# A change to a kernel

A Trainium2 kernel in Tile for eight cores. Each change is traced through the code before it is run; then its result is given, and at the end why.

## The reference

~~~python
import jax, jax.numpy as jnp
from jax import lax
import numpy as np
D_MODEL = 1024
BATCH = 1
SEQ = 1024
DEPTH = 1
GRID_W = 64
D_MIX = D_MODEL
D_CONV = D_MIX // 2
D_ATTN = D_MIX - D_CONV
HEAD_DIM = 64
N_HEADS = D_ATTN // HEAD_DIM
CONV_WIDTH = 31
NA_ROWS = 8
NA_COLS = 16
D_FF = -(-8 * D_MODEL // (3 * 256)) * 256
D_IN = 2 * D_CONV + 3 * D_ATTN
EPS = 1e-6
kernel_name = "hybrid_conformer_conv_neighbourhood_attn_block"
def rms_norm(x, g):
    xf = x.astype(jnp.float32)
    y = xf * lax.rsqrt(jnp.mean(xf * xf, axis=-1, keepdims=True) + EPS)
    return (y * g.astype(jnp.float32)).astype(x.dtype)
def layer_norm(x, g, b):
    xf = x.astype(jnp.float32)
    mu = jnp.mean(xf, axis=-1, keepdims=True)
    xc = xf - mu
    y = xc * lax.rsqrt(jnp.mean(xc * xc, axis=-1, keepdims=True) + EPS)
    return (y * g.astype(jnp.float32) + b.astype(jnp.float32)).astype(x.dtype)
def conformer_conv(a, gate, dw_kernel, dw_bias, ln_g, ln_b):
    u = a * jax.nn.sigmoid(gate)
    pad = CONV_WIDTH // 2
    y = lax.conv_general_dilated(
        u, dw_kernel[:, None, :], window_strides=(1,), padding=[(pad, pad)],
        dimension_numbers=("NWC", "WIO", "NWC"), feature_group_count=u.shape[-1])
    y = y + dw_bias
    y = layer_norm(y, ln_g, ln_b)
    return jax.nn.silu(y)
def neighbourhood_attention(q, k, v, rpb):
    B, S, H, Dh = q.shape
    rows = S // GRID_W
    kh = min(NA_ROWS, rows)
    kw = NA_COLS
    qg = q.reshape(B, rows, GRID_W, H, Dh)
    kg = k.reshape(B, rows, GRID_W, H, Dh)
    vg = v.reshape(B, rows, GRID_W, H, Dh)
    cols = jnp.arange(GRID_W)
    col_start = jnp.clip(cols - kw // 2, 0, GRID_W - kw)
    col_idx = col_start[:, None] + jnp.arange(kw)[None, :]
    col_bias_idx = col_idx - cols[:, None] + (NA_COLS - 1)
    scale = Dh ** -0.5
    def row_block(r):
        row_start = jnp.clip(r - kh // 2, 0, rows - kh)
        q_r = lax.dynamic_index_in_dim(qg, r, axis=1, keepdims=False)
        k_rows = lax.dynamic_slice_in_dim(kg, row_start, kh, axis=1)
        v_rows = lax.dynamic_slice_in_dim(vg, row_start, kh, axis=1)
        k_win = k_rows[:, :, col_idx]
        v_win = v_rows[:, :, col_idx]
        s = jnp.einsum("bqhd,brqchd->bhqrc", q_r, k_win,
                       preferred_element_type=jnp.float32) * scale
        row_bias_idx = row_start + jnp.arange(kh) - r + (NA_ROWS - 1)
        bias = rpb[:, row_bias_idx][:, :, col_bias_idx]
        s = s + jnp.transpose(bias, (0, 2, 1, 3))[None].astype(jnp.float32)
        p = jax.nn.softmax(s, axis=(-2, -1))
        return jnp.einsum("bhqrc,brqchd->bqhd", p.astype(v_win.dtype), v_win)
    out = lax.map(row_block, jnp.arange(rows))
    return jnp.moveaxis(out, 0, 1).reshape(B, S, H * Dh)
def setup_float32(seed: int = 0) -> dict:
    key = jax.random.key(0)
    ks = jax.random.split(key, 16)
    f32 = jnp.float32
    n = lambda k, shape, s: (jax.random.normal(k, shape, f32) * s).astype(f32)
    return {
        "x": n(ks[0], (BATCH, SEQ, D_MODEL), 1.0),
        "norm1_g": 1.0 + n(ks[1], (DEPTH, D_MODEL), 0.02),
        "w_in": n(ks[2], (DEPTH, D_MODEL, D_IN), D_MODEL ** -0.5),
        "q_norm_g": 1.0 + n(ks[3], (DEPTH, HEAD_DIM), 0.02),
        "k_norm_g": 1.0 + n(ks[4], (DEPTH, HEAD_DIM), 0.02),
        "rpb": n(ks[5], (DEPTH, N_HEADS, 2 * NA_ROWS - 1, 2 * NA_COLS - 1), 0.1),
        "dw_kernel": n(ks[6], (DEPTH, CONV_WIDTH, D_CONV), CONV_WIDTH ** -0.5),
        "dw_bias": n(ks[7], (DEPTH, D_CONV), 0.02),
        "conv_ln_g": 1.0 + n(ks[8], (DEPTH, D_CONV), 0.02),
        "conv_ln_b": n(ks[9], (DEPTH, D_CONV), 0.02),
        "w_out": n(ks[10], (DEPTH, D_MIX, D_MODEL), D_MIX ** -0.5),
        "norm2_g": 1.0 + n(ks[11], (DEPTH, D_MODEL), 0.02),
        "w_gate": n(ks[12], (DEPTH, D_MODEL, D_FF), D_MODEL ** -0.5),
        "w_up": n(ks[13], (DEPTH, D_MODEL, D_FF), D_MODEL ** -0.5),
        "w_down": n(ks[14], (DEPTH, D_FF, D_MODEL), D_FF ** -0.5),
    }
def reference_float32(x, norm1_g, w_in, q_norm_g, k_norm_g, rpb, dw_kernel, dw_bias,
              conv_ln_g, conv_ln_b, w_out, norm2_g, w_gate, w_up, w_down):
    B, S, _ = x.shape
    splits = [D_CONV, 2 * D_CONV, 2 * D_CONV + D_ATTN, 2 * D_CONV + 2 * D_ATTN]
    for l in range(DEPTH):
        h = rms_norm(x, norm1_g[l])
        z = h @ w_in[l]
        a, gate, q, k, v = jnp.split(z, splits, axis=-1)
        conv_out = conformer_conv(a, gate, dw_kernel[l], dw_bias[l],
                                  conv_ln_g[l], conv_ln_b[l])
        q = rms_norm(q.reshape(B, S, N_HEADS, HEAD_DIM), q_norm_g[l])
        k = rms_norm(k.reshape(B, S, N_HEADS, HEAD_DIM), k_norm_g[l])
        v = v.reshape(B, S, N_HEADS, HEAD_DIM)
        attn_out = neighbourhood_attention(q, k, v, rpb[l])
        mix = jnp.concatenate([conv_out, attn_out], axis=-1)
        x = x + mix @ w_out[l]
        h = rms_norm(x, norm2_g[l])
        x = x + (jax.nn.silu(h @ w_gate[l]) * (h @ w_up[l])) @ w_down[l]
    return x
_drawn_inputs = setup_float32
def setup_float32(seed=0):
    import zlib
    import numpy as np
    out = dict(_drawn_inputs(seed))
    spreads = {}
    factors = {'norm1_g': 5.151,
     'q_norm_g': 8.0,
     'k_norm_g': 8.0,
     'rpb': 5.783,
     'dw_bias': 11.391,
     'conv_ln_g': 19.796,
     'conv_ln_b': 19.197,
     'norm2_g': 4.093}
    for name, (base, spread) in spreads.items():
        noise = np.random.default_rng([zlib.crc32(name.encode()), seed]).standard_normal(out[name].shape)
        drawn = base * np.exp(spread * noise) if base else spread * noise
        out[name] = __import__('jax').numpy.asarray(drawn.astype(out[name].dtype))
    for name, factor in factors.items():
        out[name] = (out[name] * factor).astype(out[name].dtype)
    return out
def setup_inputs():
    return {k: jnp.asarray(v).astype(jnp.bfloat16) for k, v in setup_float32(0).items()}
def reference(**inputs):
    out = reference_float32(**{k: v.astype(jnp.float32) for k, v in inputs.items()})
    return jax.tree.map(lambda v: v.astype(jnp.bfloat16), out)
~~~

## The kernel

This version passes the check below.

~~~python
import re
import ml_dtypes
import numpy as np
import concourse.bass as bass
from concourse import mybir
from concourse.libnrt import (
    PhysicalAddress,
    get_dma_mask_from_physical,
    logical_to_physical_core_id,
)
G = [list(range(8))]
BF = mybir.dt.bfloat16
F32 = mybir.dt.float32
ACT = mybir.ActivationFunctionType
ALU = mybir.AluOpType
AX = mybir.AxisListType
POOL = mybir.EngineType.Pool
SP = mybir.EngineType.SP
AE = mybir.EngineType.Activation
EPS = 1e-6
NEG = -1e30
def input_shard_spec():
    every = ("core_a", "core_b", "hbm")
    return {
        "rpb": (None, every, None, None),
        "dw_kernel": (None, None, every),
        "dw_bias": (None, every),
        "w_gate": (None, None, "hbm"),
        "w_up": (None, None, "hbm"),
        "w_down": (None, None, "hbm"),
    }
def phys(arm, r):
    lg = arm.logical
    return logical_to_physical_core_id(lg - lg % 8 + r, arm.node_id_4 & 1, trn_type="TRN2")
def route(arm, r):
    dst = phys(arm, r)
    pa = PhysicalAddress.from_phys(dst, node_id=arm.node_id_4)
    return dict(
        pid=pa.pnc,
        routing_id=arm.pa.rid,
        dma_engine_mask=get_dma_mask_from_physical(arm.pa.phys, dst),
    )
def n_inc(arm, src, dst):
    return bin(get_dma_mask_from_physical(phys(arm, src), phys(arm, dst))).count("1")
def bc(ap, dims):
    return bass.AP(tensor=ap.tensor, offset=ap.offset, ap=[list(ap.ap[0])] + [list(d) for d in dims])
ORDER = (
    "zqk1_0:P zag0_0:P zag1_0:P zag0_1:P zag1_1:P zqk1_1:P zag0_2:P zqk1_2:P zag1_2:P zag1_3:P tg1:A "
    "zag0_3:P zqk1_3:P tg0:A U1:D qsq1:A zqk0_0:P U0:D zqk0_1:P loadL:A uc1_0:P pss1:P uc0_1:D zqk0_2:P "
    "uc0_3:P uc1_1:D uc1_2:P zqk0_3:P Ln1:A uc1_3:D zv1_0:P uc0_2:P qsq0:A zv1_1:P zv1_2:P pss0:P uc0_0:P "
    "Ex1:A cv0:P k1:D Ln0:A cv3:P Ex0:A q1:D cv1:P k0:D co3:A s7:P s5:P co0:A sb7:D zv1_3:P co1:A sb5:D "
    "cv2:P on1:A p7:A q0:D s4:P sb4:D s6:P co2:A zv0_0:P s1:P bc:P p5:A s3:P rd7:D sb1:D s2:P p4:A n7:P "
    "s0:P sb3:D zv0_1:P zv0_2:P p1:A rd5:D rd4:D zv0_3:P p3:A sb6:D pm:P rd1:D n4:P xc:D T7:P pb7:A rd3:D "
    "T4:P n5:P xq:D p6:A v7:P n3:P pb4:A sb2:D T5:P pvv:P rd6:D lnv:D on0:A T3:P n1:P sb0:D v4:P p2:A "
    "T1:P n6:D lnr:P p0:A T6:P pln:P pb5:D pb1:A rd2:D n2:P v5:P pb6:D rd0:D yc1:D v6:P n0:P v1:P pb3:A "
    "yc0:D T2:P T0:P yt1:D loadS:A pb2:D v3:P pb0:D v2:P si1:A sa1:D v0:P sa0:A xc23_0:P yt0:D xc23_1:P "
    "xc23_3:P ba:P xc23_2:P si0:A xc01_2:P xc01_0:P xc01_1:P xc01_3:P xa0:P xa1:P x2_0:D xa2:P x2_1:D "
    "tr0:P h2_0:D tr1:P xa3:P h2_1:D x2_2:D gu0:P tr2:P x2_3:D gu1:P h2_2:D tr3:P h2_3:D gu2:P gu3:P "
).split()
BANKS = (
    "zag0:1 zqk0:3 qss0:2 zv0:1 po0:1 zag1:2 zqk1:0 qss1:2 zv1:1 po1:3 s0:0 pT0:7 s1:3 pT1:1 s2:5 pT2:0 "
    "s3:4 pT3:7 s4:0 pT4:2 s5:2 pT5:4 s6:2 pT6:0 s7:0 pT7:3 pc:4 pm:4 pvv:6 pln:6 px0:7 ph0:7 px1:3 ph1:3 "
    "px2:0 ph2:0 px3:1 ph3:0 gu0:7 gu1:6 gu2:4 pw:4 pp:5 pb:6 xT0:6 xT1:7 pk:7 pR2:1 gu3:0 gu4:7 gu5:6 "
    "gu6:4 gu7:0 gu8:7 gu9:6 gu10:4 pd0:2 pd1:3 pd2:2 pd3:3 pd4:2 "
).split()
def constants():
    ident = np.eye(128, dtype=np.float32)
    p = np.arange(128)
    jbig = (p[:, None] + np.arange(248)[None, :] == 183).astype(np.float32)
    blk = (p[:, None] // 64 == p[None, :] // 64).astype(np.float32)
    i2 = (p[:, None] % 32 == np.arange(32)[None, :]).astype(np.float32)
    qr, qc = p // 8, p % 8
    st = np.clip(qr - 4, 0, 8)
    kr = np.arange(16)
    row = np.where((kr[None] >= st[:, None]) & (kr[None] < st[:, None] + 8), 0.0, NEG)
    u = np.arange(24)
    col = np.where((u[None] >= qc[:, None]) & (u[None] <= qc[:, None] + 15), 0.0, NEG)
    rest = np.concatenate([jbig, blk, i2, row, col], axis=1).astype(np.float32)
    return ident.astype(ml_dtypes.bfloat16), rest.astype(ml_dtypes.bfloat16)
def kernel(tc, ins, outs):
    nc = tc.nc
    x, w_in, out = ins["x"][0], ins["w_in"][0], outs[0][0]
    c_ident, c_rest = constants()
    d_ident = nc.inline_tensor(c_ident, name="c_ident")
    d_rest = nc.inline_tensor(c_rest, name="c_rest")
    bank_of = dict(kv.split(":") for kv in BANKS)
    with tc.sbuf_pool(name="sb", bufs=1) as sb, tc.psum_pool(name="ps", bufs=1) as ps, \
            tc.sbuf_pool(name="wk", bufs=2) as wk:
        def T(shape, dt, name):
            return sb.tile(shape, dt, name=name)
        def PS(shape, dt, name):
            return ps.tile(shape, dt, name=name, tag="b" + bank_of[name])
        ident = T([128, 128], BF, "ident")
        rest = T([128, 248 + 128 + 32 + 16 + 24], BF, "rest")
        jbig, blk1 = rest[:, 0:248], rest[:, 248:376]
        i2, rowm, colm = rest[:, 376:408], rest[:, 408:424], rest[:, 424:448]
        xown = T([128, 1024], BF, "xown")
        xt = T([128, 1024], BF, "xt")
        win = T([128, 8, 5, 64], BF, "win")
        prg = T([8, 128], BF, "prg")
        prm = T([53, 128], BF, "prm")
        prm2 = T([47, 2, 4, 32], BF, "prm2")
        f2 = T([128, 24], BF, "f2")
        wo = T([128, 8, 1024], BF, "wo")
        wg = T([128, 8, 1408], BF, "wg")
        wu = T([128, 8, 1408], BF, "wu")
        wd = T([128, 22, 512], BF, "wd")
        ho = T([128, 4, 256], BF, "ho")
        hT = [T([128, 8, 256], BF, f"hT{i}") for i in range(4)]
        mixc = T([128, 4, 128], BF, "mixc")
        mixa = T([128, 4, 128], BF, "mixa")
        x2res = T([128, 2, 512], BF, "x2res")
        h2o = T([128, 8, 128], BF, "h2o")
        h2p = T([128, 8, 128], BF, "h2p")
        rp2 = T([128, 128], F32, "rp2")
        act = T([128, 11, 256], BF, "act")
        actp = T([128, 11, 256], BF, "actp")
        fin = T([128, 8, 1024], BF, "fin")
        ACTP = [(0, 4), (4, 8), (8, 11)]
        with tc.collective(
            replica_groups=G,
            shared_outs=[hT[0][:], hT[1][:], hT[2][:], hT[3][:], mixc[:], mixa[:], x2res[:], h2p[:], rp2[:], actp[:], fin[:]],
            sems=15,
        ) as cc:
            s_c, s_a, s_h, s_x, s_r = cc.sems[0:5]
            s_act = cc.sems[5:8]
            s_f = cc.sems[8:11]
            s_z = cc.sems[11:15]
            wiv = w_in.rearrange("(k p) (g n) -> p k g n", p=128, g=5)
            def ld(o, i):
                return nc.sync.dma_start(out=o, in_=i)
            def ldw(g):
                ld(win[:, :, g, :], wiv[:, :, g, bass.ds(pid * 64, 64)])
            xv = x.rearrange("(r cb c) d -> cb r c d", r=16, cb=8)
            for arm in tc.SwitchCoreId([SP], n=128):
                ld(xt[:], xv[arm.logical % 8])
            nc.scalar.dma_start(out=ident[:], in_=d_ident[:, :])
            nc.scalar.dma_start(out=prg[:], in_=ins["norm1_g"][0].rearrange("(k p) -> k p", p=128))
            nc.scalar.preload_act_table_set("natural_log_exp_and_others")
            pid = nc.sync.partition_id()
            for g in range(4):
                ldw(g)
            par = nc.sync.snap(pid % 2)
            opar = nc.sync.snap(1 - par)
            nc.vector.memset(prm2[:], 0.0)
            nc.vector.memset(prm[:], 0.0)
            nc.vector.memset(f2[:], 0.0)
            def ldq(o, i):
                return nc.gpsimd.dma_start(out=o, in_=i)
            rp = ins["rpb"][0, 0]
            dw = ins["dw_kernel"][0]
            for g in range(2):
                ldq(prm2[8:39, g], bass.AP(tensor=dw.tensor, offset=dw.offset + 32 * g, ap=[[64, 31], [0, 4], [1, 32]]))
            ldq(rest[:], d_rest[:, :])
            ldq(f2[0:120, :], bass.AP(tensor=rp.tensor, offset=rp.offset, ap=[[31, 15], [1, 8], [1, 24]]))
            for h in range(2):
                ldq(prm[0:1, 64 * h:64 * h + 64], ins["q_norm_g" if h == 0 else "k_norm_g"][:, :])
            db = ins["dw_bias"][0]
            ld(prm[2:6, :], bass.AP(tensor=db.tensor, offset=db.offset, ap=[[16, 4], [0, 8], [1, 16]]))
            ld(prm[36:44, :], ins["norm2_g"][0].rearrange("(k p) -> k p", p=128))
            for i, nm in enumerate(("conv_ln_g", "conv_ln_b")):
                ld(prm[44 + 4 * i:48 + 4 * i, :], ins[nm][0].rearrange("(r a p) -> a r p", r=8, a=4))
            wov = ins["w_out"][0].rearrange("(h r a p) n -> h a r p n", h=2, r=8, a=4)
            def ld_wo():
                nc.gpsimd.memset(win[0:1, 0, 4, 0:2], 0.0)
                nc.gpsimd.memset(wo[0:1, :, 0:2], 0.0)
                ldw(4)
                for h in range(2):
                    for a in range(4):
                        ld(wo[:, 4 * h + a, :], wov[h, a])
                ld(xown[:], x.rearrange("(p c) d -> c p d", c=8)[bass.ds(pid, 1)].squeeze(0))
            gv = ins["w_gate"][0].rearrange("(k p) n -> p k n", p=128)
            uv = ins["w_up"][0].rearrange("(k p) n -> p k n", p=128)
            FFC = [(0, 256), (256, 640), (640, 1024), (1024, 1408)]
            def ld_ff(c):
                lo, hi = FFC[c]
                ld(wg[:, :, lo:hi], gv[:, :, lo:hi])
                ld(wu[:, :, lo:hi], uv[:, :, lo:hi])
            def ld_ff_after(c):
                lo = FFC[c][0]
                nc.gpsimd.memset(wg[0:1, 0, lo:lo + 2], 0.0)
                nc.gpsimd.memset(wu[0:1, 0, lo:lo + 2], 0.0)
                ld_ff(c)
            epsb = T([128, 1], F32, "epsb")
            nc.vector.memset(epsb[:], EPS)
            identf = T([128, 128], F32, "identf")
            mhalf = T([128, 1], F32, "mhalf")
            nc.vector.memset(mhalf[:], -0.5)
            avg = T([128, 128], BF, "avg")
            nc.vector.memset(avg[:], 1.0 / 512)
            ones_v = T([128, 8, 128], BF, "ones_v")
            nc.vector.memset(ones_v[:, :, 64:128], 1.0)
            qT = T([128, 1024], BF, "qT")
            kT = T([128, 1024], BF, "kT")
            nc.vector.memset(qT[64:128, :], 0.0)
            nc.vector.memset(kT[64:128, :], 0.0)
            U = T([128, 2, 2, 132], BF, "U")
            nc.vector.memset(U[:, :, :, 0:2], 0.0)
            nc.vector.memset(U[:, :, :, 130:132], 0.0)
            gcol = T([128, 8], F32, "gcol")
            pcol = T([128, 53], F32, "pcol")
            ssq = T([128, 2], F32, "ssq")
            rx = T([128, 1], F32, "rx")
            gq = T([128, 1], F32, "gq")
            gk = T([128, 1], F32, "gk")
            M = wd[:, 0:10, :].rearrange("p a b -> p (a b)")
            kp = T([128, 2, 44], BF, "kp")
            bedge = T([128, 3, 128], BF, "bedge")
            bint = T([128, 3, 128], BF, "bint")
            def z_mm(pz, g, h, kq):
                for kk in range(2):
                    hv = hT[kq][:, :, 128 * kk:128 * kk + 128]
                    if g == 0:
                        rhs = hv.rearrange("p b (r c) -> p r b c", r=16)[:, 8 * h:8 * h + 8]
                        dst = pz[:].rearrange("p (r b c) -> p r b c", r=8, b=8)
                    else:
                        rhs = hv[:, 4 * h:4 * h + 4]
                        dst = pz[:].rearrange("p (a b) -> p a b", a=4)
                    nc.tensor.matmul(
                        dst, lhsT=win[:, 2 * kq + kk, g:g + 2, :].rearrange("p a b -> p (a b)"), rhs=rhs,
                        start=(kq == 0 and kk == 0), stop=(kq == 3 and kk == 1))
            tile = {}
            def psum(name, shape, dt=F32):
                if name not in tile:
                    tile[name] = PS(shape, dt, name)
                return tile[name]
            srca = T([64, 8, 128], BF, "srca")
            srcc = T([128, 4, 128], BF, "srcc")
            xc = T([128, 4, 128], BF, "xc")
            xq = T([128, 4, 128], BF, "xq")
            yc = T([128, 4, 128], F32, "yc")
            cs = T([128, 4, 128], BF, "cs")
            lnv = T([128, 1], F32, "lnv")
            lnr = T([128, 1], F32, "lnr")
            x2 = T([128, 1024], BF, "x2")
            def W(shape, dt, name, tag, bufs):
                if name not in tile:
                    tile[name] = wk.tile(shape, dt, name=name, tag=tag, bufs=bufs)
                return tile[name]
            def copy(eng, dst, src):
                if eng == "A":
                    nc.scalar.activation(dst, src, ACT.Copy)
                else:
                    nc.vector.tensor_copy(out=dst, in_=src)
            def op_zag(i, e, part):
                z_mm(psum(f"zag{i}", [128, 512]), 0, i, part)
            def op_zqk(i, e, part):
                z_mm(psum(f"zqk{i}", [128, 512]), 2, i, part)
            def op_tg(i, e):
                nc.scalar.activation(W([64, 512], F32, f"tg{i}", "tg", 2)[:], tile[f"zag{i}"][64:128, :], ACT.Tanh, scale=0.5)
            def op_U(i, e):
                nc.vector.scalar_tensor_tensor(W([64, 512], BF, f"u{i}", "u", 2)[:], tile[f"tg{i}"][:], 1.0,
                                               tile[f"zag{i}"][0:64, :], ALU.add, ALU.mult)
            def op_uc(i, e, ph):
                uv = tile[f"u{i}"][:].rearrange("p (m h f) -> p f h m", h=2, f=4)
                for g in range(2):
                    (nc.gpsimd if e == "P" else nc.vector).tensor_copy(
                        out=U[32 * ph:32 * ph + 32, g, :, 2 + 64 * i:66 + 64 * i], in_=uv[32 * g:32 * g + 32, ph])
            def op_loadL(i, e):
                nc.scalar.preload_act_table_set("natural_log_exp_and_others")
            def op_loadS(i, e):
                nc.scalar.preload_act_table_set("silu_and_others")
            def op_qsq(i, e):
                nc.scalar.activation(W([128, 512], BF, f"qsq{i}", "qsq", 2)[:], tile[f"zqk{i}"][:], ACT.Square)
            def op_pss(i, e):
                nc.tensor.matmul(psum(f"qss{i}", [128, 512])[:], lhsT=blk1, rhs=tile[f"qsq{i}"][:], start=True, stop=True)
            def op_Ln(i, e):
                nc.scalar.activation(W([128, 512], F32, f"qR{i}", "f512", 2)[:], tile[f"qss{i}"][:], ACT.Ln,
                                     scale=1.0 / 64, bias=epsb[:])
            def op_Ex(i, e):
                nc.scalar.activation(tile[f"qR{i}"][:], tile[f"qR{i}"][:], ACT.Exp, scale=-0.5)
            def qk_ap(i, dst, g, lo):
                nc.vector.scalar_tensor_tensor(dst[0:64, 512 * i:512 * i + 512], tile[f"zqk{i}"][lo:lo + 64, :],
                                               g[lo:lo + 64, :], tile[f"qR{i}"][lo:lo + 64, :], ALU.mult, ALU.mult)
            def op_q(i, e):
                qk_ap(i, qT, gq, 0)
            def op_k(i, e):
                qk_ap(i, kT, gk, 64)
            def op_zv(i, e, j):
                pv = psum(f"zv{i}", [128, 4, 64])
                for k in range(8):
                    nc.tensor.matmul(pv[:, j, :], lhsT=hT[k // 2][:, 4 * i + j, 128 * (k % 2):128 * (k % 2) + 128],
                                     rhs=win[:, k, 4, :], start=(k == 0), stop=(k == 7))
            def op_on(i, e):
                copy(e, ones_v[:, 4 * i:4 * i + 4, 0:64], tile[f"zv{i}"][:])
            def op_cv(q, e):
                pc = psum("pc", [128, 4, 128])
                for d in range(10):
                    f, o = divmod(d - 4, 2)
                    nc.tensor.matmul(pc[:, q, :], lhsT=M[:, 1280 * q + 128 * d:1280 * q + 128 * d + 128],
                                     rhs=U[:, q // 2, o, 2 + f:130 + f], start=(d == 0), stop=(d == 9))
            def op_co(q, e):
                if e == "A":
                    nc.scalar.activation(srcc[:, q, :], tile["pc"][:, q, :], ACT.Identity, bias=pcol[:, 2 + q:3 + q])
                else:
                    nc.vector.tensor_scalar(srcc[:, q, :], tile["pc"][:, q, :], pcol[:, 2 + q:3 + q], None, ALU.add)
            def send(dst, src, sem, pattern, **sizes):
                inc = cc.remote_dma_broadcast_einops(dst[:], src[:], remote_sem=sem, rearrange=pattern, sizes=sizes)
                cc.wait_inc(sem, inc, acquire=[dst[:]])
            def op_bc(i, e):
                send(mixc, srcc, s_c, "R (S p) a t -> S (R p) a t", p=16)
                ld_ff_after(1)
            def op_ba(i, e):
                send(mixa, srca, s_a, "R (a p) S t -> S (R p) a t", a=4, p=16)
                ld_ff_after(2)
            def keys(j):
                lo, hi = max(j - 1, 0), min(j + 2, 8)
                return lo, hi - lo
            def op_s(j, e):
                lo, n = keys(j)
                nc.tensor.matmul(psum(f"s{j}", [128, 384])[:, 0:128 * n], lhsT=qT[:, 128 * j:128 * j + 128],
                                 rhs=kT[:, 128 * lo:128 * (lo + n)], start=True, stop=True)
            SBUFS = 3 * [("sbias", 3)] + 2 * [("tg", 2)] + 2 * [("f512", 2)] + [("sbias", 3)]
            sb_done = []
            def op_sb(j, e):
                lo, n = keys(j)
                bt = bint[:] if 0 < j < 7 else (bedge[:, 1:3] if j == 0 else bedge[:, 0:2])
                nc.vector.tensor_tensor_reduce(
                    W([128, 384], F32, f"sb{j}", *SBUFS[len(sb_done)])[:, 0:128 * n], tile[f"s{j}"][:, 0:128 * n],
                    bt.rearrange("p a b -> p (a b)"), scale=-1.0, scalar=3e38, op0=ALU.add, op1=ALU.min,
                    accum_out=W([128, 1], F32, f"nm{j}", "nm", 8)[:])
                sb_done.append(j)
            def op_p(j, e):
                n = 128 * keys(j)[1]
                nc.scalar.activation(W([128, 384], BF, f"p{j}", "p", 8)[:, 0:n], tile[f"sb{j}"][:, 0:n], ACT.Exp,
                                     bias=tile[f"nm{j}"][:], scale=-1.0, accum_out=W([128, 1], F32, f"den{j}", "den", 8)[:])
            def op_rd(j, e):
                nc.vector.reciprocal(W([128, 1], F32, f"rd{j}", "rd", 8)[:], tile[f"den{j}"][:])
            def op_n(j, e):
                pv = tile[f"p{j}"][:, 0:128 * keys(j)[1]]
                (nc.gpsimd if e == "P" else nc.vector).tensor_scalar(pv, pv, tile[f"rd{j}"][:], 1.0, ALU.mult, ALU.mult)
            def op_T(j, e):
                pt = psum(f"pT{j}", [128, 3, 128], BF)
                for b in range(keys(j)[1]):
                    nc.tensor.transpose(pt[:, b, :], tile[f"p{j}"][:, 128 * b:128 * b + 128], ident[:])
            def op_pb(j, e):
                n = keys(j)[1]
                copy(e, W([128, 3, 128], BF, f"ptb{j}", "ptb", 6)[:, 0:n], tile[f"pT{j}"][:, 0:n])
            def op_v(j, e):
                lo, n = keys(j)
                po = psum(f"po{j // 4}", [128, 4, 128])
                for b in range(n):
                    nc.tensor.matmul(po[:, j % 4, :], lhsT=ones_v[:, lo + b, :], rhs=tile[f"ptb{j}"][:, b, :],
                                     start=(b == 0), stop=(b == n - 1))
            def op_sa(i, e):
                copy(e, srca[:].rearrange("p c (r b) -> p b r c", b=8)[:, 4 * i:4 * i + 4],
                     tile[f"po{i}"][0:64].rearrange("p b (r c) -> p b r c", c=8))
            def op_pm(i, e):
                pm = psum("pm", [128, 128])
                for a in range(4):
                    nc.tensor.matmul(pm[:], lhsT=avg[:], rhs=mixc[:, a, :], start=(a == 0), stop=(a == 3))
            def op_xc(i, e):
                nc.vector.tensor_tensor(xc[:], mixc[:], bc(tile["pm"][:], [(0, 4), (1, 128)]), ALU.subtract)
            def op_xq(i, e):
                nc.vector.tensor_tensor(xq[:], xc[:], xc[:], ALU.mult)
            def op_pvv(i, e):
                pvv = psum("pvv", [128, 1])
                for a in range(4):
                    nc.tensor.matmul(pvv[:], lhsT=xq[:, a, :], rhs=avg[:, 0:1], start=(a == 0), stop=(a == 3))
            def op_lnv(i, e):
                nc.vector.tensor_scalar(lnv[:], tile["pvv"][:], EPS, None, ALU.add)
            def op_lnr(i, e):
                nc.gpsimd.tensor_tensor(lnr[:], lnv[:], mhalf[:], ALU.pow)
            def op_pln(i, e):
                nc.tensor.matmul(psum("pln", [128, 128])[:], lhsT=bc(lnr[:], [(0, 128)]), rhs=identf[:], start=True, stop=True)
            def op_yc(i, e):
                hs = slice(2 * i, 2 * i + 2)
                nc.vector.tensor_tensor(yc[:, hs], xc[:, hs], bc(tile["pln"][:], [(0, 2), (1, 128)]), ALU.mult)
            def op_yt(i, e):
                for a in range(2 * i, 2 * i + 2):
                    nc.vector.tensor_scalar(yc[:, a], yc[:, a], pcol[:, 44 + a:45 + a], pcol[:, 48 + a:49 + a],
                                            ALU.mult, ALU.add)
            def op_si(i, e):
                hs = slice(2 * i, 2 * i + 2)
                nc.scalar.activation(cs[:, hs], yc[:, hs], ACT.Silu)
            def op_xi(q, e):
                nc.tensor.matmul(psum(f"px{q}", [128, 256])[:], lhsT=ident[:], rhs=xown[:, 256 * q:256 * q + 256],
                                 start=True, stop=False)
            has_x = {q: f"xi{q}:P" in ORDER for q in range(4)}
            done_w = {q: 0 for q in range(4)}
            def wout(q, cols):
                for c in cols:
                    done_w[q] += 1
                    nc.tensor.matmul(psum(f"px{q}", [128, 256])[:], lhsT=cs[:, c, :] if c < 4 else mixa[:, c - 4, :],
                                     rhs=wo[:, c, 256 * q:256 * q + 256],
                                     start=(done_w[q] == 1 and not has_x[q]), stop=(done_w[q] == 8))
            def op_xc01_(q, e):
                wout(q, (0, 1))
            def op_xc23_(q, e):
                wout(q, (2, 3))
            def op_xa(q, e):
                wout(q, (4, 5, 6, 7))
            def op_x2_(q, e):
                cols = slice(256 * q, 256 * q + 256)
                if has_x[q]:
                    copy(e, x2[:, cols], tile[f"px{q}"][:])
                else:
                    nc.vector.tensor_tensor(x2[:, cols], tile[f"px{q}"][:], xown[:, cols], ALU.add)
            def op_tr(q, e):
                ph = psum(f"ph{q}", [128, 2, 128], BF)
                for k in range(2):
                    nc.tensor.transpose(ph[:, k, :], x2[:, 256 * q + 128 * k:256 * q + 128 * k + 128], ident[:])
            def op_h2_(q, e):
                if e == "A":
                    for k in range(2):
                        nc.scalar.activation(h2o[:, 2 * q + k, :], tile[f"ph{q}"][:, k, :], ACT.Copy,
                                             scale=pcol[:, 36 + 2 * q + k:37 + 2 * q + k])
                else:
                    nc.vector.tensor_tensor(h2o[:, 2 * q:2 * q + 2], tile[f"ph{q}"][:],
                                            bc(pcol[:, 36 + 2 * q:38 + 2 * q], [(1, 2), (0, 128)]), ALU.mult)
            gu_done = []
            def up(b, s, hh, ks=range(8), first=True, last=True):
                pgu = psum(f"gu{b}", [128, 2, 2, 128])
                whole = first and last
                for w, wt in enumerate((wg, wu)):
                    for k in ks:
                        nc.tensor.matmul(pgu[:, w, s, :], lhsT=wt[:, k, 128 * b:128 * b + 128], rhs=hh[:, k, :],
                                         start=(first and k == ks[0] and (whole or w == 0)),
                                         stop=(last and k == ks[-1] and (whole or w == 1)))
            def op_gu(q, e):
                for b in range(3):
                    up(b, 0, h2o, range(2 * q, 2 * q + 2), first=not gu_done, last=len(gu_done) == 3)
                gu_done.append(q)
            def win_scale(eng, g0, g1, k0=0, k1=8):
                for k in range(k0, k1):
                    eng.tensor_scalar(win[:, k, g0:g1], win[:, k, g0:g1], gcol[:, k:k + 1], 1.0, ALU.mult, ALU.mult)
            ENG = mybir.EngineType
            OPS = {k: v for k, v in locals().items() if k.startswith("op_")}
            with tc.manual_schedule(engines={ENG.PE, ENG.Activation, ENG.DVE, ENG.Pool, ENG.SP}):
                pw = PS([128, 128], F32, "pw")
                def warm(n):
                    for _ in range(n):
                        nc.tensor.matmul(pw[:], lhsT=avg[:], rhs=avg[:], start=True, stop=True)
                warm(22)
                pp = PS([128, 64], BF, "pp")
                xs = T([128, 1024], BF, "xs")
                nc.scalar.activation(xs[:, 0:512], xt[:, 0:512], ACT.Square, accum_out=ssq[:, 0:1])
                nc.vector.scalar_tensor_tensor(xs[:, 512:1024], xt[:, 512:1024], 1.0, xt[:, 512:1024],
                                               ALU.mult, ALU.mult, accum_out=ssq[:, 1:2])
                nc.vector.tensor_scalar(ssq[:, 1:2], ssq[:, 1:2], 1.0 / 1024, EPS, ALU.mult, ALU.add)
                nc.scalar.activation(rx[:], ssq[:, 0:1], ACT.Ln, bias=ssq[:, 1:2], scale=1.0 / 1024)
                nc.scalar.activation(rx[:], rx[:], ACT.Exp, scale=-0.5)
                nc.scalar.preload_act_table_set("exp_and_others")
                nc.tensor.transpose(pp[:, 56:64], prg[:, :], ident[0:8, 0:8])
                nc.vector.tensor_copy(out=gcol[:], in_=pp[:, 56:64])
                warm(14)
                for lo, hi in ((0, 256), (256, 512), (512, 1024)):
                    nc.vector.tensor_scalar(xs[:, lo:hi], xt[:, lo:hi], rx[:], 1.0, ALU.mult, ALU.mult)
                xT = [PS([128, 4, 128], BF, f"xT{i}") for i in range(2)]
                for k in range(8):
                    nc.tensor.transpose(xT[k // 4][:, k % 4, :], xs[:, 128 * k:128 * k + 128], ident[:])
                for i in range(4):
                    nc.vector.tensor_copy(out=ho[:, i, :], in_=xT[i // 2][:, 2 * (i % 2):2 * (i % 2) + 2].rearrange("p a b -> p (a b)"))
                    inc = cc.remote_dma_broadcast_einops(hT[i][:], ho[:, i, :], remote_sem=s_z[i], repeat="R p f -> S p R f")
                    cc.wait_inc(s_z[i], inc, acquire=[hT[i][:]])
                ld_wo()
                ld_ff(0)
                warm(8)
                pb = PS([128, 16, 24], F32, "pb")
                for kr in range(16):
                    nc.tensor.matmul(pb[:, kr, :], lhsT=jbig[:, 120 - 8 * kr:248 - 8 * kr], rhs=f2[:], start=True, stop=True)
                warm(9)
                nc.tensor.transpose(pp[:, 0:53], prm[:, :], ident[0:53, 0:53])
                pk = PS([128, 2, 48], BF, "pk")
                for g in range(2):
                    nc.tensor.transpose(pk[:, g, 0:47], prm2[:, g].rearrange("p a b -> p (a b)"), ident[0:47, 0:47])
                win_scale(nc.vector, 0, 4, 0, 4)
                nc.vector.tensor_copy(out=pcol[:], in_=pp[:, 0:53])
                for ph in range(4):
                    rows = slice(32 * ph, 32 * ph + 32)
                    nc.vector.tensor_scalar(kp[rows], pk[rows, :, ph:ph + 44], 0.5, None, ALU.mult)
                win_scale(nc.vector, 0, 4, 4, 8)
                nc.vector.tensor_scalar(gq[:], pcol[:, 0:1], 0.125, None, ALU.mult)
                nc.vector.tensor_copy(out=gk[:], in_=pcol[:, 0:1])
                warm(8)
                def tap_matrix(eng, q):
                    kv = kp[:, q // 2, 7:44]
                    eng.tensor_tensor(bc(M[:, 1280 * q:1280 * q + 1280], [(128, 10), (16, 8), (1, 16)]),
                                      bc(i2[:, 16 * (q % 2):16 * (q % 2) + 16], [(0, 10), (0, 8), (1, 16)]),
                                      bc(kv, [(4, 10), (-1, 8), (0, 16)]), ALU.mult)
                nc.gpsimd.tensor_copy(out=identf[:], in_=ident[:])
                tap_matrix(nc.gpsimd, 0)
                tap_matrix(nc.gpsimd, 1)
                nc.gpsimd.tensor_tensor(win[:, :, 4], win[:, :, 4], bc(gcol[:], [(1, 8), (0, 64)]), ALU.mult)
                for b in range(3):
                    nc.vector.tensor_tensor(
                        bedge[:, b, :].rearrange("p (r c) -> p r c", r=16),
                        pb[:, :, 8 * b:8 * b + 8], bc(rowm, [(1, 16), (0, 8)]), ALU.add)
                for b in range(3):
                    nc.vector.tensor_tensor(
                        bint[:, b, :].rearrange("p (r c) -> p r c", r=16),
                        bedge[:, b, :].rearrange("p (r c) -> p r c", r=16),
                        bc(colm[:, 8 * b:8 * b + 8], [(0, 16), (1, 8)]), ALU.add)
                tap_matrix(nc.vector, 2)
                tap_matrix(nc.vector, 3)
                for entry in ORDER:
                    m = re.fullmatch(r"([A-Za-z]+(?:2_|01_|23_)?)(\d*)(_\d)?:(.)", entry)
                    name, idx, part, eng = m.groups()
                    args = () if part is None else (int(part[1:]),)
                    OPS["op_" + name](int(idx) if idx else None, eng, *args)
                dv = ins["w_down"][0].rearrange("(h k p) n -> h p k n", h=2, p=128)
                ssq2 = T([128, 2], F32, "ssq2")
                def sq2(i):
                    sq = wk.tile([128, 512], BF, name=f"x2sq{i}", tag="qsq")
                    nc.scalar.activation(sq[:], x2[:, 512 * i:512 * i + 512], ACT.Square, accum_out=ssq2[:, i:i + 1])
                sq2(0)
                sq2(1)
                ss = T([128, 1], F32, "ss")
                nc.vector.tensor_tensor(ss[:], ssq2[:, 0:1], ssq2[:, 1:2], ALU.add)
                r2l = T([128, 1], F32, "r2l")
                nc.vector.tensor_scalar(r2l[:], ss[:], 1.0 / 1024, EPS, ALU.mult, ALU.add)
                r2 = T([128, 1], BF, "r2")
                nc.gpsimd.tensor_tensor(r2[:], r2l[:], mhalf[:], ALU.pow)
                RR = T([128, 256], F32, "RR")
                for arm in tc.SwitchCoreId([POOL], n=128):
                    me = arm.logical % 8
                    p_, o_ = me & 1, me ^ 1
                    cc.remote_dma(h2p[:], h2o[:], remote_sem=s_h, **route(arm, o_))
                    cc.remote_dma(x2res[:, 0, :], x2[:, 512 * p_:512 * p_ + 512], remote_sem=s_x, **route(arm, me))
                    cc.remote_dma(x2res[:, 1, :], x2[:, 512 - 512 * p_:1024 - 512 * p_], remote_sem=s_x, **route(arm, o_))
                cc.wait_inc(s_h, 16, acquire=[h2p[:]])
                cc.wait_inc(s_x, 32, acquire=[x2res[:]])
                pR2 = PS([128, 128], F32, "pR2")
                nc.tensor.matmul(pR2[:], lhsT=bc(r2[:], [(0, 128)]), rhs=ident[:], start=True, stop=True)
                nc.scalar.activation(RR[:, 0:128], pR2[:], ACT.Copy)
                for arm in tc.SwitchCoreId([POOL], n=128):
                    me = arm.logical % 8
                    cc.remote_dma(rp2[:], RR[:, 0:128], remote_sem=s_r, **route(arm, me ^ 1))
                cc.wait_inc(s_r, 16, acquire=[rp2[:]])
                ld_ff_after(3)
                nc.gpsimd.memset(wd[0:1, 0, 0:2], 0.0)
                nc.gpsimd.memset(wd[0:1, 11, 0:2], 0.0)
                ld(wd[:, 0:11, :], dv[bass.ds(par, 1)].squeeze(0))
                ld(wd[:, 11:22, :], dv[bass.ds(opar, 1)].squeeze(0))
                up(3, 0, h2o)
                nc.vector.tensor_copy(out=RR[:, 128:256], in_=rp2[:])
                def act_block(b):
                    gr = wk.tile([128, 256], F32, name=f"gr{b}", tag="gr")
                    nc.vector.tensor_tensor(gr[:], tile[f"gu{b}"][:, 0].rearrange("p a b -> p (a b)"), RR[:], ALU.mult)
                    nc.scalar.activation(gr[:], gr[:], ACT.Silu)
                    ur = wk.tile([128, 256], F32, name=f"ur{b}", tag="ur")
                    nc.vector.tensor_tensor(ur[:], tile[f"gu{b}"][:, 1].rearrange("p a b -> p (a b)"), RR[:], ALU.mult)
                    nc.vector.tensor_tensor(act[:, b, :], ur[:], gr[:], ALU.mult)
                for ci, (b0, b1) in enumerate(ACTP):
                    for b in range(b0, b1):
                        if f"gu{b}" not in tile:
                            up(b, 0, h2o)
                        up(b, 1, h2p)
                        act_block(b)
                    for arm in tc.SwitchCoreId([POOL], n=128):
                        me = arm.logical % 8
                        cc.remote_dma(actp[:, b0:b1, :], act[:, b0:b1, :], remote_sem=s_act[ci], **route(arm, me ^ 1))
                    cc.wait_inc(s_act[ci], 16, acquire=[actp[:, b0:b1, :]])
                res = T([128, 2, 512], BF, "res")
                ov = out.rearrange("(p j) d -> p j d", j=8)
                for f, (s, c0, c1) in enumerate(((0, 0, 512), (1, 0, 256), (1, 256, 512))):
                    pd = PS([128, c1 - c0], F32, f"pd{f}")
                    for b in range(22):
                        src = act[:, b, 128 * s:128 * s + 128] if b < 11 else actp[:, b - 11, 128 - 128 * s:256 - 128 * s]
                        nc.tensor.matmul(pd[:], lhsT=src, rhs=wd[:, b, c0:c1], start=(b == 0), stop=(b == 21))
                    nc.vector.tensor_tensor(res[:, s, c0:c1], pd[:], x2res[:, s, c0:c1], ALU.add)
                    for arm in tc.SwitchCoreId([POOL, SP], n=128):
                        me = arm.logical % 8
                        o = 512 * (me & 1)
                        if me != 0:
                            cc.remote_dma(fin[:, me ^ s, o + c0:o + c1], res[:, s, c0:c1],
                                          remote_sem=s_f[f], **route(arm, 0))
                        else:
                            nc.sync.dma_start(out=ov[:, s, c0:c1], in_=res[:, s, c0:c1])
                            view = [fin[:, r ^ s, 512 * (r & 1) + c0:512 * (r & 1) + c1] for r in range(1, 8)]
                            cc.wait_inc(s_f[f], sum(n_inc(arm, r, 0) for r in range(1, 8)), acquire=view)
                            for js, cl in ((slice(2 + s, 8, 2), 0), (slice(1 - s, 8, 2), 512)):
                                nc.sync.dma_start(out=ov[:, js, cl + c0:cl + c1], in_=fin[:, js, cl + c0:cl + c1])
~~~

## The check

Each version is built for the chip and then run in the instruction-level simulator with its race detector on. The run must end, and the outputs must be finite and agree with the reference within bounds. A version can fail by a data race, a semaphore race, a deadlock, NaN or inf, wrong values, a read of memory that it has not written, or a refusal by the build. The simulator fills memory that was never written with NaN and refuses most reads of bytes that still belong to an earlier tile. Tile gives a tile its slot at its first write; tiles of one tag take their slots in the order in which the code first writes them, while other ready work may be reordered; a deadlock over slots is found when the kernel is built.

## Change 1, to the kernel above

~~~diff
--- before.py
+++ after.py
@@ -100,6 +100,7 @@
         prg = T([8, 128], BF, "prg")
         prm = T([53, 128], BF, "prm")
         prm2 = T([47, 2, 4, 32], BF, "prm2")
+        prm4 = T([47, 4, 64], BF, "prm4")
         f2 = T([128, 24], BF, "f2")
         wo = T([128, 8, 1024], BF, "wo")
         wg = T([128, 8, 1408], BF, "wg")
@@ -131,30 +132,29 @@
                 return nc.sync.dma_start(out=o, in_=i)
             def ldw(g):
                 ld(win[:, :, g, :], wiv[:, :, g, bass.ds(pid * 64, 64)])
+            nc.vector.memset(prm4[:], 0.0)
             xv = x.rearrange("(r cb c) d -> cb r c d", r=16, cb=8)
             for arm in tc.SwitchCoreId([SP], n=128):
                 ld(xt[:], xv[arm.logical % 8])
             nc.scalar.dma_start(out=ident[:], in_=d_ident[:, :])
             nc.scalar.dma_start(out=prg[:], in_=ins["norm1_g"][0].rearrange("(k p) -> k p", p=128))
+            dw = ins["dw_kernel"][0]
+            nc.scalar.dma_start(out=prm4[8:39], in_=bass.AP(tensor=dw.tensor, offset=dw.offset, ap=[[64, 31], [0, 4], [1, 64]]))
             nc.scalar.preload_act_table_set("natural_log_exp_and_others")
             pid = nc.sync.partition_id()
             for g in range(4):
                 ldw(g)
             par = nc.sync.snap(pid % 2)
             opar = nc.sync.snap(1 - par)
-            nc.vector.memset(prm2[:], 0.0)
             nc.vector.memset(prm[:], 0.0)
             nc.vector.memset(f2[:], 0.0)
             def ldq(o, i):
                 return nc.gpsimd.dma_start(out=o, in_=i)
             rp = ins["rpb"][0, 0]
-            dw = ins["dw_kernel"][0]
-            for g in range(2):
-                ldq(prm2[8:39, g], bass.AP(tensor=dw.tensor, offset=dw.offset + 32 * g, ap=[[64, 31], [0, 4], [1, 32]]))
             ldq(rest[:], d_rest[:, :])
-            ldq(f2[0:120, :], bass.AP(tensor=rp.tensor, offset=rp.offset, ap=[[31, 15], [1, 8], [1, 24]]))
             for h in range(2):
                 ldq(prm[0:1, 64 * h:64 * h + 64], ins["q_norm_g" if h == 0 else "k_norm_g"][:, :])
+            ldq(f2[0:120, :], bass.AP(tensor=rp.tensor, offset=rp.offset, ap=[[31, 15], [1, 8], [1, 24]]))
             db = ins["dw_bias"][0]
             ld(prm[2:6, :], bass.AP(tensor=db.tensor, offset=db.offset, ap=[[16, 4], [0, 8], [1, 16]]))
             ld(prm[36:44, :], ins["norm2_g"][0].rearrange("(k p) -> k p", p=128))
@@ -443,6 +443,7 @@
                 nc.scalar.preload_act_table_set("exp_and_others")
                 nc.tensor.transpose(pp[:, 56:64], prg[:, :], ident[0:8, 0:8])
                 nc.vector.tensor_copy(out=gcol[:], in_=pp[:, 56:64])
+                nc.gpsimd.tensor_copy(out=prm2[:], in_=prm4[:].rearrange("r f (g c) -> r g f c", g=2))
                 warm(14)
                 for lo, hi in ((0, 256), (256, 512), (512, 1024)):
                     nc.vector.tensor_scalar(xs[:, lo:hi], xt[:, lo:hi], rx[:], 1.0, ALU.mult, ALU.mult)
@@ -482,6 +483,8 @@
                 tap_matrix(nc.gpsimd, 0)
                 tap_matrix(nc.gpsimd, 1)
                 nc.gpsimd.tensor_tensor(win[:, :, 4], win[:, :, 4], bc(gcol[:], [(1, 8), (0, 64)]), ALU.mult)
+                tap_matrix(nc.vector, 2)
+                tap_matrix(nc.vector, 3)
                 for b in range(3):
                     nc.vector.tensor_tensor(
                         bedge[:, b, :].rearrange("p (r c) -> p r c", r=16),
@@ -491,8 +494,6 @@
                         bint[:, b, :].rearrange("p (r c) -> p r c", r=16),
                         bedge[:, b, :].rearrange("p (r c) -> p r c", r=16),
                         bc(colm[:, 8 * b:8 * b + 8], [(0, 16), (1, 8)]), ALU.add)
-                tap_matrix(nc.vector, 2)
-                tap_matrix(nc.vector, 3)
                 for entry in ORDER:
                     m = re.fullmatch(r"([A-Za-z]+(?:2_|01_|23_)?)(\d*)(_\d)?:(.)", entry)
                     name, idx, part, eng = m.groups()
~~~

### Trace

1. The hunks, in order.
 - New tile `prm4` [47,4,64] bf16 in pool `sb` (512 bytes per partition).
 - A DVE memset of `prm4` is added at the head. `dw` is bound earlier, and one ACT-queue DMA writes `prm4[8:39]`. The `prm2` memset and its two Pool-queue DMAs go. The `f2` load moves behind the two gain loads.
 - A Pool `tensor_copy` from `prm4` to `prm2` is added after the `gcol` copy.
 - `tap_matrix(nc.vector, 2)` and `3` move ahead of the `bedge` and `bint` loops. They touch `M` (a view of `wd`), `kp` and `i2`.

2. Space. Small tiles are rounded to 32 bytes.
 - Pool `sb`, `ident` through `f2`: 11968 with `prm4`. `wo`, `wg`, `wu` and `wd` add 83968, giving 95936. `ho`, `hT`, `mixc`, `mixa`, `x2res`, `h2o`, `h2p`, `rp2`, `act`, `actp` and `fin` add 54784, giving 150720.
 - `epsb` through `bint` add 10144, giving 160864. `srca` through `x2` add 9280, giving 170144. `xs`, the small statistics, `RR` and `res` add 5248, giving 175392.
 - Pool `wk`: tg 4096, u 2048, qsq 2048, f512 4096, sbias 4608, nm/den/rd 768, p 6144, ptb 4608, gr and ur 4096, in all 32512.
 - The total is 207904. The Trainium skill's SBUF page gives 224 − 16, about 208 KiB usable, so about 5088 remain.

3. Does the new DMA carry the right elements? Its source pattern `[[64, 31], [0, 4], [1, 64]]` gives row t, copy f, channel c at 64t + c. The largest is 30·64 + 63 = 1983, the last element of a 31 × 64 shard. The destination `prm4[8:39]` is [31,4,64], the same shape, with partitions on dim 0 only. The zero step is on the source, and no destination element is named twice. Both sides are bf16, so no cast is asked of the ACT queue, which the skill's DMA page would reserve for GpSimd. The outer size 31 confines it to one engine, with 124 short runs, far below 65,535.

4. Who writes every byte of `prm4` before the Pool copy? The memset covers rows 0–46 and the DMA overwrites rows 8–38. Both name the tile, so Tile orders memset, DMA and copy. The memset is the first DVE instruction written and needs nothing from ACT; ACT's DMA waiting on it forms no cycle.

5. Does `prm2` receive the former contents? `"r f (g c) -> r g f c"` with g = 2 gives `prm2[r,g,f,c] = prm4[r,f,32g+c]`. At r=8, g=0, f=0, c=0 that is dw[0,0]. At r=20, g=1, f=2, c=5 it is dw[12,37]. At r=38, g=1, f=3, c=31 it is dw[30,63]. The removed pair put dw[t,32g+c] at row 8+t for each of four copies: identical. Rows 0–7 and 39–46 come as zeros from `prm4`, so removing the `prm2` memset leaves no unwritten byte under the [47,128] transposes.

6. Is the Pool copy legal and ordered? Both operands are SBUF, partitions 0–46, and the source has three free dims with steps 32, 64, 1. Each Q7 core reads and writes its own partitions; no earlier Pool compute wrote `prm4`. The reader, `nc.tensor.transpose(pk[:, g, 0:47], prm2[:, g]...)`, is later and on another engine, so Tile gives it a wait. Behind the copy, the Pool queue holds the `hT` sends. They are delayed until the small DMA lands, but that DMA depends on no send. No cycle forms, even across cores.

7. `f2` moved: its memset still precedes it, and `pb`'s matmuls read it later. The gain loads write `prm[0:1]`, disjoint from `prm[2:6]`, `[36:44]` and `[44:52]`. The move changes only issue order.

8. Can taps 2 and 3 run before the biases? `kp` is written by four DVE `tensor_scalar` instructions above them, and `i2` is in `rest`, loaded from DRAM. They write `M[:, 2560:5120]`, disjoint from the Pool's halves and inside `wd[:, 0:10]`. Neither bias loop reads `M`. Both SBUF inputs start at partition 0, so the two-quadrant hang condition on the skill's VectorE page does not arise. The later `memset(wd[0:1, 0, 0:2])` still follows the `cv` reads.

9. Could delaying `bedge` trap bank 6? `pb` holds tag `b6` until `pb[:, :, 8 * b:8 * b + 8]` has been read three times. The next b6 tile is `pvv`, far down `ORDER`. The taps ahead of the reads need only `kp` and `rest`; `kp` needs `pk` in bank 7, whose transposes are already ahead on PE. No wait returns to `pvv`, and nothing new touches PSUM.

10. No fault was met. The riskiest new access is the full read of `prm4` by the Pool copy; `nc.vector.memset(prm4[:], 0.0)` together with the tracked DMA closes it. Space is the closest margin and fits by about 5088 bytes. The forecast is a pass with unchanged values.

Verdict before the run: it passes the check (chance of passing: 92 in 100).

### Result

The version passed the check.

## Why change 1 passed

A near version gave wrong values:

~~~text
AssertionError: relative error 1.180088e+00 > 2e-2
assert 1.1800879097489387 < 0.02
~~~

From that version to this one:

~~~diff
--- before.py
+++ after.py
@@ -133,4 +133,5 @@
             def ldw(g):
                 ld(win[:, :, g, :], wiv[:, :, g, bass.ds(pid * 64, 64)])
+            nc.vector.memset(prm4[:], 0.0)
             xv = x.rearrange("(r cb c) d -> cb r c d", r=16, cb=8)
             for arm in tc.SwitchCoreId([SP], n=128):
@@ -146,5 +147,4 @@
             par = nc.sync.snap(pid % 2)
             opar = nc.sync.snap(1 - par)
-            nc.vector.memset(prm4[:], 0.0)
             nc.vector.memset(prm[:], 0.0)
             nc.vector.memset(f2[:], 0.0)
~~~

Tile takes its dependencies from the order in which the code writes the accesses, so the position of a line decides which write of `prm4` survives. That rule comes from the Tile layer that builds the kernel, not from a skill page or the message.

The easiest place to break is the pair of writes to `prm4`. `nc.vector.memset(prm4[:], 0.0)` covers rows 0 to 46, and `nc.scalar.dma_start(out=prm4[8:39], ...)` puts the 31 tap rows over rows 8 to 38. With the memset written ahead of the DMA, the DMA waits for it, and `nc.gpsimd.tensor_copy(out=prm2[:], ...)` reads taps with zeros around them.

The near version differs only in that line's position: it stood beside `nc.vector.memset(prm[:], 0.0)`, after the DMA. Tile still ordered the two writes, so there was no race and no NaN. The ordered memset wiped the taps. `prm2`, `kp` and `M` then became zero, and the convolution output was just its bias from `op_co`. The message, relative error 1.180088e+00 against 2e-2, fits finite wrong values; it names no tile, but no other line differs. Behaviour of either version on a chip: not run.

The trace in hindsight. The forecast was right. Step 4 decided it: it puts the memset ahead of the DMA and the DMA ahead of the Pool copy, the very order the near version broke. Step 5 carries the taps element by element into `prm2`, and step 10 names the right line.

Step 2 miscounts, without harm to the verdict: `srca` through `x2` add 10304 bytes, not 9280, so the space total is 208928 bytes against about 208 KiB, leaving about 3,900 and not the 5088 that steps 2 and 10 give. Recounted: the source pattern ends at element 1983; 31 × 4 gives 124 runs.

The pass settles that the kernel fits, that the moved tap matrices cause no deadlock over slots, and that the values agree. No step rested on left-out lines.

To carry over. When a change adds a tile that is zeroed and then partly filled by a DMA, check that the memset is written before the DMA in the code: Tile orders them as written, so a memset placed later wipes the data without any race report.
